# Where the reciprocal standard deviation of the final LayerNorm's last column part is written and read, on VectorE and GpSimd

A Trainium2 kernel in raw Bass, reviewed for correctness before it was run.

## The reference

~~~python
import jax, jax.numpy as jnp
from jax import lax
import numpy as np
D_MODEL = 1024
BATCH = 1
SEQ = 512
DEPTH = 1
DEC_BATCH = 1
DEC_SEQ = 64
PAST_LEN = 1024
CHUNK = 64
N_META = 16
POOL_W = D_MODEL // 2
POOL_WINDOWS = (2, 4, 8, 16)
N_POOL_GROUPS = len(POOL_WINDOWS)
POOL_GC = POOL_W // N_POOL_GROUPS
POOL_STATE = max(POOL_WINDOWS) - 1
SB_HEADS = 8
SB_HEAD_DIM = 64
ATTN_W = SB_HEADS * SB_HEAD_DIM
QBLOCK = 128
D_FF = 4 * D_MODEL
IN_W = POOL_W + 3 * ATTN_W + 2 * D_MODEL
LN_EPS = 1e-5
ALPHA = (2.0 * DEPTH) ** 0.25
BETA_INIT = (8.0 * DEPTH) ** -0.25
SB_SCALE = SB_HEAD_DIM ** -0.5
kernel_name = "hybrid_pool_stickbreak_streaming_step"
def _layer_norm(x, g, b):
    xf = x.astype(jnp.float32)
    mu = jnp.mean(xf, axis=-1, keepdims=True)
    var = jnp.mean(jnp.square(xf - mu), axis=-1, keepdims=True)
    return ((xf - mu) * lax.rsqrt(var + LN_EPS) * g + b).astype(x.dtype)
def _multiscale_pool(u, u_past, n_past):
    B, T, C = u.shape
    full = jnp.concatenate([u_past, u], axis=1)
    csum = jnp.concatenate([jnp.zeros((B, 1, C), jnp.float32),
                            jnp.cumsum(full.astype(jnp.float32), axis=1)], axis=1)
    hi = csum[:, POOL_STATE + 1:]
    pos = jnp.arange(T)
    outs = []
    for g, w in enumerate(POOL_WINDOWS):
        sl = slice(g * POOL_GC, (g + 1) * POOL_GC)
        lo = csum[:, POOL_STATE + 1 - w: POOL_STATE + 1 - w + T, sl]
        cnt = jnp.minimum(w, n_past + pos + 1).astype(jnp.float32)[None, :, None]
        outs.append((hi[..., sl] - lo) / cnt)
    mean = jnp.concatenate(outs, axis=-1)
    pooled = (mean - u.astype(jnp.float32)).astype(u.dtype)
    return pooled, full[:, -POOL_STATE:]
def _sb_block(q_blk, q_idx, keys, vals):
    z = jnp.einsum('bqhd,bkhd->bhqk', q_blk, keys).astype(jnp.float32) * SB_SCALE
    visible = jnp.arange(keys.shape[1])[None, :] < q_idx[:, None]
    log_keep = jnp.where(visible, jax.nn.log_sigmoid(-z), 0.0)
    tail = lax.cumsum(log_keep, axis=3, reverse=True) - log_keep
    weight = jnp.where(visible, jnp.exp(jax.nn.log_sigmoid(z) + tail), 0.0)
    return jnp.einsum('bhqk,bkhd->bqhd', weight.astype(vals.dtype), vals)
def _stick_breaking_attention(q, keys, vals, n_hist):
    B, T, H, Dh = q.shape
    nblk = -(-T // QBLOCK)
    t_pad = nblk * QBLOCK
    q_pad = jnp.pad(q, ((0, 0), (0, t_pad - T), (0, 0), (0, 0)))
    q_blocks = q_pad.reshape(B, nblk, QBLOCK, H, Dh).transpose(1, 0, 2, 3, 4)
    idx_blocks = (n_hist + jnp.arange(t_pad)).reshape(nblk, QBLOCK)
    out = lax.map(lambda a: _sb_block(a[0], a[1], keys, vals), (q_blocks, idx_blocks))
    return out.transpose(1, 0, 2, 3, 4).reshape(B, t_pad, H, Dh)[:, :T]
def _layer(h, k_hist, v_hist, u_past, n_past, w_in, b_in, w_pool_grp, pool_scale, w_br_pool, w_br_attn,
           w_out, b_out, ln1_g, ln1_b, w_mlp1, b_mlp1, w_mlp2, b_mlp2, ln2_g, ln2_b):
    B, T, _ = h.shape
    z = h @ w_in + b_in
    u, q, k, v, ga, gb = jnp.split(
        z, [POOL_W, POOL_W + ATTN_W, POOL_W + 2 * ATTN_W, POOL_W + 3 * ATTN_W,
            POOL_W + 3 * ATTN_W + D_MODEL], axis=-1)
    pooled, u_state = _multiscale_pool(u, u_past, n_past)
    pooled = pooled.reshape(B, T, N_POOL_GROUPS, POOL_GC)
    pool_out = jnp.einsum('btgc,gcd->btgd', pooled, w_pool_grp).reshape(B, T, POOL_W) * pool_scale
    q = q.reshape(B, T, SB_HEADS, SB_HEAD_DIM)
    k = k.reshape(B, T, SB_HEADS, SB_HEAD_DIM)
    v = v.reshape(B, T, SB_HEADS, SB_HEAD_DIM)
    keys = jnp.concatenate([k_hist, k], axis=1)
    vals = jnp.concatenate([v_hist, v], axis=1)
    attn = _stick_breaking_attention(q, keys, vals, k_hist.shape[1]).reshape(B, T, ATTN_W)
    mix = jax.nn.sigmoid(ga) * (pool_out @ w_br_pool) + jax.nn.sigmoid(gb) * (attn @ w_br_attn)
    h = _layer_norm(ALPHA * h + (mix @ w_out + b_out), ln1_g, ln1_b)
    f = jnp.square(jax.nn.relu(h @ w_mlp1 + b_mlp1)) @ w_mlp2 + b_mlp2
    h = _layer_norm(ALPHA * h + f, ln2_g, ln2_b)
    return h, k, v, u_state
def setup_inputs(seed: int = 0) -> dict:
    key = jax.random.key(seed)
    ks = jax.random.split(key, 24)
    def nrm(k, shape, scale):
        return jax.random.normal(k, shape, jnp.float32) * scale
    return {
        "x_prompt": nrm(ks[0], (BATCH, SEQ, D_MODEL), 1.0),
        "x_sample": nrm(ks[1], (DEC_BATCH, DEC_SEQ, D_MODEL), 1.0),
        "cache_k": nrm(ks[2], (DEPTH, DEC_BATCH, PAST_LEN, SB_HEADS, SB_HEAD_DIM), 1.0),
        "cache_v": nrm(ks[3], (DEPTH, DEC_BATCH, PAST_LEN, SB_HEADS, SB_HEAD_DIM), 1.0),
        "state_pool": nrm(ks[4], (DEPTH, DEC_BATCH, POOL_STATE, POOL_W), 1.0),
        "meta": nrm(ks[5], (N_META, D_MODEL), 1.0),
        "ln_in_g": 1.0 + nrm(ks[6], (D_MODEL,), 0.05),
        "ln_in_b": nrm(ks[7], (D_MODEL,), 0.02),
        "w_in": nrm(ks[8], (DEPTH, D_MODEL, IN_W), D_MODEL ** -0.5),
        "b_in": nrm(ks[9], (DEPTH, IN_W), 0.02),
        "w_pool_grp": nrm(ks[10], (DEPTH, N_POOL_GROUPS, POOL_GC, POOL_GC), POOL_GC ** -0.5),
        "pool_scale": 1.0 + nrm(ks[11], (DEPTH, POOL_W), 0.1),
        "w_br_pool": nrm(ks[12], (DEPTH, POOL_W, D_MODEL), POOL_W ** -0.5 * BETA_INIT),
        "w_br_attn": nrm(ks[13], (DEPTH, ATTN_W, D_MODEL), ATTN_W ** -0.5 * BETA_INIT),
        "w_out": nrm(ks[14], (DEPTH, D_MODEL, D_MODEL), D_MODEL ** -0.5 * BETA_INIT),
        "b_out": nrm(ks[15], (DEPTH, D_MODEL), 0.02),
        "ln1_g": 1.0 + nrm(ks[16], (DEPTH, D_MODEL), 0.05),
        "ln1_b": nrm(ks[17], (DEPTH, D_MODEL), 0.02),
        "w_mlp1": nrm(ks[18], (DEPTH, D_MODEL, D_FF), D_MODEL ** -0.5 * BETA_INIT),
        "b_mlp1": nrm(ks[19], (DEPTH, D_FF), 0.02),
        "w_mlp2": nrm(ks[20], (DEPTH, D_FF, D_MODEL), D_FF ** -0.5 * BETA_INIT),
        "b_mlp2": nrm(ks[21], (DEPTH, D_MODEL), 0.02),
        "ln2_g": 1.0 + nrm(ks[22], (DEPTH, D_MODEL), 0.05),
        "ln2_b": nrm(ks[23], (DEPTH, D_MODEL), 0.02),
    }
def reference(x_prompt, x_sample, cache_k, cache_v, state_pool, meta, ln_in_g, ln_in_b, w_in, b_in,
              w_pool_grp, pool_scale, w_br_pool, w_br_attn, w_out, b_out, ln1_g, ln1_b,
              w_mlp1, b_mlp1, w_mlp2, b_mlp2, ln2_g, ln2_b):
    B = x_prompt.shape[0]
    meta_rows = jnp.broadcast_to(meta.astype(x_prompt.dtype)[None], (B, N_META, D_MODEL))
    hp = _layer_norm(jnp.concatenate([meta_rows, x_prompt], axis=1), ln_in_g, ln_in_b)
    hs = _layer_norm(x_sample, ln_in_g, ln_in_b)
    kp_l, vp_l, up_l, ks_l, vs_l, us_l = [], [], [], [], [], []
    for l in range(DEPTH):
        wl = (w_in[l], b_in[l], w_pool_grp[l], pool_scale[l], w_br_pool[l], w_br_attn[l], w_out[l], b_out[l],
              ln1_g[l], ln1_b[l], w_mlp1[l], b_mlp1[l], w_mlp2[l], b_mlp2[l], ln2_g[l], ln2_b[l])
        zero_hist = jnp.zeros((B, 0, SB_HEADS, SB_HEAD_DIM), hp.dtype)
        zero_pool = jnp.zeros((B, POOL_STATE, POOL_W), hp.dtype)
        hp, kp, vp, up = _layer(hp, zero_hist, zero_hist, zero_pool, 0, *wl)
        hs, ks_, vs_, us = _layer(hs, cache_k[l], cache_v[l], state_pool[l], POOL_STATE, *wl)
        kp_l.append(kp); vp_l.append(vp); up_l.append(up)
        ks_l.append(ks_); vs_l.append(vs_); us_l.append(us)
    y_prompt = hp[:, N_META:]
    return (y_prompt, hs, jnp.stack(kp_l), jnp.stack(vp_l), jnp.stack(up_l),
            jnp.stack(ks_l), jnp.stack(vs_l), jnp.stack(us_l))
_drawn_inputs = setup_inputs
def setup_inputs(seed=0):
    import zlib
    import numpy as np
    out = dict(_drawn_inputs(seed))
    spreads = {}
    factors = {'cache_k': 8.0,
     'cache_v': 3.957,
     'state_pool': 4.142,
     'ln_in_b': 2.737,
     'pool_scale': 3.919,
     'b_out': 3.435,
     'ln1_b': 2.84,
     'b_mlp1': 6.828,
     'b_mlp2': 3.356,
     'ln2_b': 2.912}
    for name, (base, spread) in spreads.items():
        noise = np.random.default_rng([zlib.crc32(name.encode()), seed]).standard_normal(out[name].shape)
        drawn = base * np.exp(spread * noise) if base else spread * noise
        out[name] = __import__('jax').numpy.asarray(drawn.astype(out[name].dtype))
    for name, factor in factors.items():
        out[name] = (out[name] * factor).astype(out[name].dtype)
    return out
~~~

## The kernel before

This version passed the check below.

Parts that the change does not touch are left out, as marked.

~~~python
from contextlib import ExitStack
import concourse.bass as bass
from concourse import mybir
F32 = mybir.dt.float32
F32R = mybir.dt.float32r
BF16 = mybir.dt.bfloat16
ALU = mybir.AluOpType
ACT = mybir.ActivationFunctionType
P = 128
D_MODEL, META, SEQ, DEC, PAST = 1024, 16, 512, 64, 1024
HEADS, HD = 8, 64
ATTN_W, POOL_W, D_FF = HEADS * HD, 512, 4096
POOL_WINDOWS = (2, 4, 8, 16)
STATE = max(POOL_WINDOWS) - 1
T = META + SEQ + DEC
TA = SEQ + DEC
HT, HA = T // 2, TA // 2
KC = D_MODEL // P
PAIRS = HEADS // 2
ALPHA = 2.0 ** 0.25
SB_SCALE = HD ** -0.5
LN_EPS = 1e-5
NEG = -1.0e30
BANK = 512
EXP_AND_LN, SIGMOIDS = 6, 2
UNIT = KC * P
U_K, U_Q, U_V, U_U, U_GATE, U_BR, U_OUT = 0, 4, 8, 12, 16, 32, 40
U_MLP1, U_MLP2 = 48, 56
UNITS = 64
RAW, SPLIT = 4, 2
N_K, N_Q, N_U, N_GATE, N_BR, N_OUT = 0, 4, 8, 12, 28, 36
N_MLP1, N_MLP2 = 44, 52
HIDDEN = 8
PRS = 4
OPS = 7
WU = PRS * 2 * P
B11, B21, B22, V5, V6, T3, V4 = range(OPS)
MOVING = (B11, B21, V6, V5, T3, B22, V4)
ORDER = (0, 3, 2, 1, 4, 5, 6)
W_AL, W_SI, W_X, W_DE, W_AP, W_DP, W_GA = range(OPS)
SETS = [("out", 0, 0), ("out", 0, 1)]
for _p in (1, 2, 3):
    SETS += [("in", _p, 0), ("in", _p, 1)] + ([("out", _p, 0), ("out", _p, 1)] if _p < 3 else [])
N_SETS = len(SETS)
# ... lines 45 to 61 left out
F_AT = {f: n for n, f in enumerate(f_order())}
F_TILES = 7 * PRS
PAIR_AT = (0, 3, 1, 2)
PAIRS_OF = (slice(0, 4, 3), slice(1, 3))
HI_ORDER = (B11, B22, V5, V6, B21, T3, V4)
LO_ORDER = (B11, V5, V6, B21, T3, B22, V4)
# ... lines 68 to 70 left out
V_BIN, V_PSCALE, V_BOUT = 0, 32, 36
V_LNIN_G, V_LNIN_B, V_LN1_G, V_LN1_B, V_LN2_G, V_LN2_B = 44, 52, 60, 68, 76, 84
V_B1, V_B2, V_COUNT = 92, 124, 132
C_U, C_Q, C_K, C_GATE = 0, 4, 8, 16
QS = [max(0, P * b - META) for b in range(5)]
QW = [SEQ - q for q in QS]
SLOTS = 4
TAIL = T - P
SAMPLE_BLOCKS = [(8, 7, 6), (5, 4, 3), (2, 1, 0)]
ITEMS = 3 + HEADS
ZS = 3 * BANK
LATE_AT, LATE_W = {2: 0, 3: QW[2], 4: QW[2] + QW[3]}, QW[2] + QW[3] + QW[4]
EARLY_AT, EARLY_W = {0: 0, 1: BANK}, BANK + QW[1]
SP_LATE = 2 * EARLY_W
SP_W = SP_LATE + 2 * LATE_W
def is_late(i):
    return i >= 3 and (i - 3) % 2 == 0
BLANK_FROM = 5
# ... lines 89 to 108 left out
HALVES = [(u, h) for u in range(U_U, U_BR) for h in range(2)]
SHARES = [(0, 0), (3, 1), (3, 1)] + [(2, 1), (4, 1)] * 4
STARTS = [sum(a + b for a, b in SHARES[:i]) for i in range(ITEMS + 1)]
assert STARTS[-1] == len(HALVES)
BEFORE = [HALVES[STARTS[i]:STARTS[i] + SHARES[i][0]] for i in range(ITEMS)]
AFTER = [HALVES[STARTS[i] + SHARES[i][0]:STARTS[i + 1]] for i in range(ITEMS)]
LAG = 4
UP = META + SEQ
UT = UP + STATE + DEC
# ... lines 118 to 123 left out
def encoder_step(nc, x, wstream, wsets_d, vecs_d, bv_d, kc_d, vc_d, state_d, wpool_d, y_out, k_out, v_out, s_out):
    with ExitStack() as ctx:
# ... lines 126 to 128 left out
        def sem(name):
            return ctx.enter_context(nc.semaphore(name))
# ... lines 131 to 168 left out
        KQ = 3 * P
# ... lines 170 to 227 left out
        z = ctx.enter_context(nc.psum_tensor("z", [P, 6, BANK], F32))
        xo = z[:, 3:5, :]
        pair_out = z[:, 4, :]
        lin = ctx.enter_context(nc.psum_tensor("lin", [P, 2, BANK], F32))
# ... lines 232 to 236 left out
        SET_IN = 16
        HS_SUMS = 1 + 3 * PRS
# ... lines 239 to 328 left out
        block = ctx.enter_context(nc.Block())
        def vec(col):
            return vecs[:, bass.ds(col, 1)]
        BY_DVE0 = (6, 8)
        SQ_ACT0 = (0, 1, 2, 6, 3, 4)
        SQ_DVE0 = (5, 7)
        WARM, WARM_PAIR, WARM_KEYS = 8, 2, 3
# ... lines 336 to 398 left out
        def r2_mean(p):
            return z[:, p, 0:width2(p)]
        def r2_sq(p):
            return xo[:, p, 0:width2(p)]
        def r2_rstd(p):
            return small[:, 0:width2(p)] if p else z[:, 2, 0:width2(p)]
        def r2_shift(h):
# ... lines 406 to 443 left out
        V_ORDER = (4, 2, 3, 0, 1)
# ... lines 445 to 447 left out
        def _(sp):
# ... lines 449 to 513 left out
            for k in range(KC):
                sp.wait_ge(n2_out, k + 1)
                sp.dma_start(y_out[:, k, PARTS2[0]], r2[:, k, PARTS2[0]]).then_inc(y_stored, 16)
            c = PARTS2[LAST2]
            sp.wait_ge(n2_out, KC * LAST2 + 2)
            sp.dma_start(y_out[:, 0:2, c], r2[:, 0:2, c]).then_inc(y_stored, 16)
            sp.wait_ge(n2_out_g, 1)
            sp.dma_start(y_out[:, G_FROM2, c], r2[:, G_FROM2, c]).then_inc(y_stored, 16)
            sp.wait_ge(n2_out, KC * LAST2 + 4)
            sp.dma_start(y_out[:, 2:4, c], r2[:, 2:4, c]).then_inc(y_stored, 16)
            sp.wait_ge(n2_out_g, 2)
            sp.dma_start(y_out[:, KC - 1, c], r2[:, KC - 1, c]).then_inc(y_stored, 16)
            sp.wait_ge(y_stored, 16 * (KC + 5))
            sp.wait_ge(k_stored, 16)
# ... lines 528 to 530 left out
        def _(pe):
# ... lines 532 to 1011 left out
            def sums2(p):
# ... lines 1013 to 1015 left out
                pe.wait_ge(n2_sumsq[p], KC - KEPT2)
                pe.matmul(r2_sq(p), inv_2[:, :], sumsq2[:, c], start=True, stop=True).then_inc(n2_terms, 1)
            def last_sums(k):
                c, n = PARTS2[LAST2], SUMMED2[LAST2] - KEPT2
                if k == 5:
                    pe.wait_ge(n2_sum[LAST2], n)
                    pe.matmul(r2_mean(LAST2), inv_2[:, :], sum2[:, c], start=True, stop=False, skip_group_check=True)
                elif k == 7:
                    pe.wait_ge(n2_sumsq[LAST2], n)
                    pe.matmul(r2_sq(LAST2), inv_2[:, :], sumsq2[:, c], start=True, stop=False, skip_group_check=True)
            def last_term(m, stop):
                pe.wait_ge(*r2_ready(m, LAST2))
                return pe.matmul(r2_mean(LAST2), inv_2[:, :], r2[:, m, PARTS2[LAST2]], start=False, stop=stop,
                                 skip_group_check=True)
            def last_square(m, stop):
                pe.wait_ge(n2_sq[LAST2], m - KEPT2 + 1)
                return pe.matmul(r2_sq(LAST2), inv_2[:, :], sq2[:, m % 2, PARTS2[LAST2]], start=False, stop=stop,
                                 skip_group_check=True)
# ... lines 1034 to 1061 left out
        def _(act):
# ... lines 1063 to 1108 left out
            def root(ln, h):
                c = ln.cols(h)
                rstd = ln.rstd[:, 0, c]
                act.wait_ge(*ln.count("var", h, 2))
                nc.scalar.activation(rstd, ln.var[:, 0, c], ACT.Ln).then_inc(ln.s["guess"], 1)
                act.wait_ge(*ln.count("guess", h, 1))
                nc.scalar.activation(rstd, rstd, ACT.Exp, scale=-0.5).then_inc(ln.s["guess"], 1)
                act.wait_ge(*ln.count("guess", h, 2))
                nc.scalar.activation(ln.sumsq[:, 0, c], rstd, ACT.Square).then_inc(ln.s["guess"], 1)
            def norm_hi(ln, k, h):
                act.wait_ge(*ln.count("scaled", h, k + 1))
# ... lines 1120 to 1148 left out
            def key_out(m, h):
# ... lines 1150 to 1153 left out
                nc.scalar.activation(k_t[:, m, half0(h)], lin[:, m % 2, 0:HT], ACT.Identity,
                                     bias=vec(V_BIN + C_K + m)).then_inc(bank_free[m % 2], 1)
            act.wait_ge(n0_summed, 1)
            nc.scalar.activation(mean0[:, :], r0_mean(0), ACT.Copy).then_inc(n0_mean, 1)
# ... lines 1158 to 1263 left out
            def after_half(u, h):
                if h:
                    split((u + 2) // 4, (u + 2) % 4)
                elif u < U_GATE:
                    m = u - U_U
                    act.wait_ge(half_done, N_U + m + 1)
                    nc.scalar.activation(u_t[:, m, 0:HT], lin[:, 0, 0:HT], ACT.Identity,
                                         bias=vec(V_BIN + C_U + m)).then_inc(bank_free[0], 1)
                else:
                    m = u - U_GATE
                    act.wait_ge(half_done, N_GATE + m + 1)
                    nc.scalar.activation(gates[:, m // KC, m % KC, 0:HA], lin[:, 0, 0:HA], ACT.Identity,
                                         bias=vec(V_BIN + C_GATE + m)).then_inc(bank_free[0], 1)
            def pair_hi(pair, i):
                act.wait_ge(qk_done, i + 1)
# ... lines 1279 to 1329 left out
            def residual_hi(m):
                act.wait_ge(bank_free[0], N_BR + m + 1)
                act.wait_ge(bank_free[1], N_BR + m + 1)
                nc.scalar.activation(r1[:, m, :], h_hi[:, m, META:T].bitcast(F32), ACT.Identity,
                                     bias=vec(V_BOUT + m), scale=ALPHA).then_inc(n1_prep1, 1)
            def split_out(m):
                if m >= 2:
# ... lines 1337 to 1378 left out
            def norm1_hi(k, h):
                act.wait_ge(n1_scaled, KC * h + k + 1)
                nc.scalar.activation(h_hi[:, k, META + h * HA:META + (h + 1) * HA], r1[:, k, half(h)], ACT.Identity,
                                     bias=vec(V_LN1_B + k)).then_inc(n1_hi, 1)
            def split_mlp1(j):
                split_kept(U_MLP1 + j, mlp1_home(j), U_OUT + (1, 2, 5, 6)[j])
# ... lines 1385 to 1416 left out
            def relu(u, dst, bank):
                nc.scalar.activation(dst, lin[:, bank, 0:HA], ACT.Relu, bias=vec(V_B1 + u)).then_inc(bank_free[bank], 1)
            def first_tile(j, h):
                n, e = 4 * h + j, j % 2
# ... lines 1421 to 1520 left out
            def residual2(m):
                act.wait_ge(hs_made, HS_SUMS)
                act.wait_ge(b2_made, 1)
                nc.scalar.activation(r2[:, m, :], r1[:, m, :], ACT.Identity, bias=b2_now[:, m:m + 1], scale=ALPHA)\
                    .then_inc(r2_based, 1)
            first_tile(0, 0)
# ... lines 1527 to 1611 left out
            def first_chunk2(h):
                act.wait_ge(bank_free[h], N_MLP2 + 1)
                nc.scalar.activation(first_r2[:, half(h)], r2[:, 0, half(h)], ACT.Copy, scale=-1.0)\
                    .then_inc(n2_first, 1)
            def square2_first(m):
                if m == 0:
                    act.wait_ge(n2_d0, 2)
                else:
                    for h in range(2):
                        act.wait_ge(*r2_ready(m, h))
                nc.scalar.activation(sq2[:, m, :], r2[:, m, :], ACT.Square).then_inc(n2_sq0, 1)
            def square2(m, p):
                act.wait_ge(*r2_ready(m, p))
                if m < KEPT2 + 2:
                    act.wait_ge(n2_sumsq0, 1)
                else:
                    act.wait_ge(n2_sumsq[p], m - KEPT2 - 1)
                c = PARTS2[p]
                nc.scalar.activation(sq2[:, m % 2, c], r2[:, m, c], ACT.Square).then_inc(n2_sq[p], 1)
            def mean2_out(p):
                c = PARTS2[p]
                if p == LAST2:
                    act.wait_ge(n2_last_mean, 1)
                else:
# ... lines 1636 to 1638 left out
            def root2(p):
                c = PARTS2[p]
                act.wait_ge(n2_var, 2 * p + 2)
                nc.scalar.activation(rstd2[:, c], r2_sq(p), ACT.Ln).then_inc(n2_guess, 1)
                act.wait_ge(n2_guess, 3 * p + 1)
                nc.scalar.activation(rstd2[:, c], rstd2[:, c], ACT.Exp, scale=-0.5).then_inc(n2_guess, 1)
                act.wait_ge(n2_guess, 3 * p + 2)
                nc.scalar.activation(sumsq2[:, c], rstd2[:, c], ACT.Square).then_inc(n2_guess, 1)
            def norm2_out(k, p):
                c = PARTS2[p]
                act.wait_ge(n2_scaled, KC * p + k + 1)
                nc.scalar.activation(r2[:, k, c], r2[:, k, c], ACT.Identity, bias=vec(V_LN2_B + k))\
                    .then_inc(n2_out, 1)
            for m in range(1, 4):
# ... lines 1653 to 1661 left out
            for m in range(KEPT2, KC):
                square2(m, 0)
            for p in range(LAST2):
                mean2_out(p)
                root2(p)
# ... lines 1667 to 1673 left out
                square2(7, p + 1)
            mean2_out(LAST2)
            root2(LAST2)
            for k in range(G_FROM2):
                norm2_out(k, LAST2)
            act.wait_ge(n2_out, KC * LAST2 + G_FROM2)
            act.dma_start(y_out[:, G_FROM2 - 2:G_FROM2, PARTS2[LAST2]], r2[:, G_FROM2 - 2:G_FROM2, PARTS2[LAST2]])\
                .then_inc(y_stored, 16)
        @block.vector
        def _(dve):
            tt = nc.vector.tensor_tensor
            stt = nc.vector.scalar_tensor_tensor
            def split(q4, j):
                dve.wait_ge(hi_split, 4 * q4 + j + 1)
# ... lines 1688 to 1698 left out
            def norm_shift(ln, h):
                dve.wait_ge(ln.s["shift_mm"], h + 1)
                nc.vector.tensor_scalar(ln.shift[:, 0, ln.cols(h)], ln.shift_bank(h), D_MODEL / P, None,
                                        ALU.mult).then_inc(ln.s["shift"], 1)
            def shifted(ln, k):
                tt(ln.r[:, bass.ds(k, 1), :], ln.r[:, bass.ds(k, 1), :], ln.shift[:, 0:1, :], ALU.subtract)\
                    .then_inc(ln.s["d"], 1)
            def variance(ln, h):
                c = ln.cols(h)
                dve.wait_ge(*ln.count("msq", h, 1))
                nc.vector.scalar_tensor_tensor(out=ln.var[:, 0, c], in0=ln.sq_bank(h), scalar=LN_EPS,
                                               in1=ln.var[:, 0, c], op0=ALU.add, op1=ALU.subtract)\
                    .then_inc(ln.s["var"], 1)
                dve.wait_ge(*ln.count("var", h, 1))
                nc.vector.tensor_scalar(ln.var[:, 0, c], ln.var[:, 0, c], LN_EPS, None, ALU.max)\
                    .then_inc(ln.s["var"], 1)
            def centre(ln, h):
# ... lines 1716 to 1721 left out
            def inverse(ln, h):
                c = ln.cols(h)
                dve.wait_ge(*ln.count("guess", h, 3))
                stt(out=ln.sumsq[:, 0, c], in0=ln.var[:, 0, c], scalar=-0.5, in1=ln.sumsq[:, 0, c],
                    op0=ALU.mult, op1=ALU.mult).then_inc(ln.s["rstd"], 1)
                dve.wait_ge(*ln.count("rstd", h, 1))
                stt(out=ln.rstd[:, 0, c], in0=ln.sumsq[:, 0, c], scalar=1.5, in1=ln.rstd[:, 0, c],
                    op0=ALU.add, op1=ALU.mult).then_inc(ln.s["rstd"], 1)
                dve.wait_ge(*ln.count("rstd", h, 2))
            def norm_scale(ln, k, h):
                c, n = ln.cols(h), ln.by_dve[h]
                if k < n:
                    dve.wait_ge(*ln.count("centred_v", h, k + 1))
                else:
                    dve.wait_ge(*ln.count("centred_g", h, k - n + 1))
                stt(out=ln.r[:, k, c], in0=ln.r[:, k, c], scalar=vec(ln.g + k), in1=ln.rstd[:, 0, c],
                    op0=ALU.mult, op1=ALU.mult).then_inc(ln.s["scaled"], 1)
            def norm_lo(ln, k, h):
                c = ln.cols(h)
                cc = slice(ln.col + c.start, ln.col + c.stop)
                dve.wait_ge(*ln.count("hi", h, k + 1))
                stt(out=h_lo[:, k, cc], in0=ln.r[:, k, c], scalar=vec(ln.b + k), in1=h_hi[:, k, cc].bitcast(F32),
                    op0=ALU.add, op1=ALU.subtract).then_inc(ln.s["lo"], 1)
            def scale_half(ln, h, between=None):
# ... lines 1746 to 1769 left out
            def inverse0(h):
                c, out = half0(h), r0_rstd(h)
                dve.wait_ge(n0_guess, 3 * h + 1)
                nc.vector.tensor_scalar(out, r0_sq(h), LN_EPS, -0.5, ALU.add, ALU.mult).then_inc(n0_rstd, 1)
                dve.wait_ge(n0_guess, 3 * h + 3)
                dve.wait_ge(n0_rstd, 3 * h + 1)
                tt(out, out, guess0[:, c], ALU.mult).then_inc(n0_rstd, 1)
                dve.wait_ge(n0_rstd, 3 * h + 2)
                stt(out=out, in0=out, scalar=1.5, in1=rstd0[:, c], op0=ALU.add, op1=ALU.mult).then_inc(n0_rstd, 1)
                dve.wait_ge(n0_rstd, 3 * h + 3)
            def square_taken0(k, h):
# ... lines 1781 to 1785 left out
            def scale0(k, h):
# ... lines 1787 to 1790 left out
                dve.wait_ge(*square_taken0(k, h))
                stt(out=r0[:, k, half0(h)], in0=r0[:, k, half0(h)], scalar=vec(V_LNIN_G + k), in1=r0_rstd(h),
                    op0=ALU.mult, op1=ALU.mult).then_inc(n0_scaled, 1)
            def norm0_lo(k, h):
                dve.wait_ge(n0_hi, KC * h + k + 1)
                stt(out=h_lo[:, k, half0(h)], in0=r0[:, k, half0(h)], scalar=vec(V_LNIN_B + k),
                    in1=h_hi[:, k, half0(h)].bitcast(F32), op0=ALU.add, op1=ALU.subtract).then_inc(n0_lo, 1)
            def split_keys(m):
# ... lines 1799 to 1826 left out
            norm0_lo(7, 1)
            nc.vector.tensor_scalar(bq8[:, :], vecs[:, V_BIN + C_Q:V_BIN + C_Q + 4], SB_SCALE, None, ALU.mult)\
                .then_inc(bq8_done, 1)
            def add_bias(out, src, col, freed=None):
                op = nc.vector.tensor_scalar(out, src, vec(col), None, ALU.add)
                if freed is not None:
                    op.then_inc(freed, 1)
            split(1, 0)
            dve.wait_ge(q_zero, 1)
            for m in range(4):
                split_next(1, m)
                dve.wait_ge(unit_done, U_Q + m + 1)
                nc.vector.tensor_scalar(q_t[:, m, HA:SEQ], lin[:, 1, 0:SEQ - HA], vec(V_BIN + C_Q + m), SB_SCALE,
                                        ALU.add, ALU.mult)
                for e in range(2):
                    rows = slice(64 * e, 64 * e + 64)
                    last = nc.vector.tensor_scalar(q_s[rows, 2 * m + e, :], lin[rows, 1, SEQ - HA:HA],
                                                   vecs[rows, V_BIN + C_Q + m:V_BIN + C_Q + m + 1], SB_SCALE,
                                                   ALU.add, ALU.mult)
                last.then_inc(bank_free[1], 1)
            def softplus(i):
# ... lines 1848 to 1856 left out
                for p, (a, b) in enumerate(pieces(i)):
                    dve.wait_ge(ln_done, n + p + 1)
                    at, src = (sa[:, a:b], zf[:, a:b]) if i < 3 else (both(sa, i, a, b), both_z(i, a, b))
                    nc.vector.scalar_tensor_tensor(out=at, in0=src, scalar=0.0, in1=at,
                                                   op0=ALU.max, op1=ALU.add).then_inc(sp_done, 1)
                    run = adds_upto(i, p) - adds(i, p)
# ... lines 1863 to 1923 left out
            def pool_scale(s):
                dve.wait_ge(pool_mm, s + 1)
                if s < 4:
                    nc.vector.tensor_scalar(u_t[:, s, META:UP], small[:, :], vec(V_PSCALE + s), None, ALU.mult)\
                        .then_inc(pool_scaled, 1)
                else:
                    for g in range(4):
                        last = nc.vector.tensor_scalar(u_t[:, g, UP + STATE:UT], small[:, bass.ts(g, DEC)],
                                                       vec(V_PSCALE + g), None, ALU.mult)
                    last.then_inc(pool_scaled, 1)
            def values_out():
# ... lines 1935 to 1983 left out
            def residual_lo(m):
                dve.wait_ge(n1_prep1, m + 1)
                stt(out=r1[:, m, :], in0=h_lo[:, m, META:T].bitcast(F32), scalar=ALPHA, in1=r1[:, m, :],
                    op0=ALU.mult, op1=ALU.add).then_inc(n1_prep, 1)
            for m in range(8):
# ... lines 1989 to 2023 left out
            def variance1(h):
                c = half(h)
                dve.wait_ge(n1_msq, h + 1)
                stt(out=var1[:, c], in0=r1_sq(h), scalar=LN_EPS, in1=var1[:, c], op0=ALU.add, op1=ALU.subtract)\
                    .then_inc(n1_var, 1)
                dve.wait_ge(n1_var, 2 * h + 1)
                nc.vector.tensor_scalar(var1[:, c], var1[:, c], LN_EPS, None, ALU.max).then_inc(n1_var, 1)
            def centre1(h):
                dve.wait_ge(n1_mean, h + 1)
                for k in range(BY_DVE1):
                    tt(r1[:, k, half(h)], r1[:, k, half(h)], r1_mean(h), ALU.subtract).then_inc(n1_centred_v, 1)
            def inverse1(h):
                c = half(h)
                dve.wait_ge(n1_guess, 3 * h + 3)
                stt(out=sumsq1[:, c], in0=var1[:, c], scalar=-0.5, in1=sumsq1[:, c], op0=ALU.mult, op1=ALU.mult)\
                    .then_inc(n1_rstd, 1)
                dve.wait_ge(n1_rstd, 2 * h + 1)
                stt(out=r1_shift(h), in0=sumsq1[:, c], scalar=1.5, in1=rstd1[:, c], op0=ALU.add, op1=ALU.mult)\
                    .then_inc(n1_rstd, 1)
                dve.wait_ge(n1_rstd, 2 * h + 2)
            def scale1(k, h):
                if k < BY_DVE1:
                    dve.wait_ge(n1_centred_v, BY_DVE1 * h + k + 1)
                else:
                    dve.wait_ge(n1_centred_g, (KC - BY_DVE1) * h + k - BY_DVE1 + 1)
                stt(out=r1[:, k, half(h)], in0=r1[:, k, half(h)], scalar=vec(V_LN1_G + k), in1=r1_shift(h),
                    op0=ALU.mult, op1=ALU.mult).then_inc(n1_scaled, 1)
            def norm1_lo(k, h):
                cc = slice(META + h * HA, META + (h + 1) * HA)
                dve.wait_ge(n1_hi, KC * h + k + 1)
                stt(out=h_lo[:, k, cc], in0=r1[:, k, half(h)], scalar=vec(V_LN1_B + k),
                    in1=h_hi[:, k, cc].bitcast(F32), op0=ALU.add, op1=ALU.subtract).then_inc(n1_lo, 1)
            def square_of(n, dst, src):
# ... lines 2057 to 2065 left out
            def other_sums(i, b12, b21, b22):
                n = 4 * i
                dve.wait_ge(t_made, n + 1)
                stt(out=f_sum[:, V6 - V5, :], in0=f_sum[:, 0, :], scalar=-1.0, in1=b22, op0=ALU.mult,
                    op1=ALU.subtract).then_inc(t_made, 1)
                tt(f_sum[:, T3 - V5, :], b22, b12, ALU.subtract).then_inc(t_made, 1)
                dve.wait_ge(t_made, n + 2)
                stt(out=f_sum[:, V4 - V5, :], in0=f_sum[:, V6 - V5, :], scalar=-1.0, in1=b21, op0=ALU.mult,
                    op1=ALU.subtract).then_inc(t_made, 1)
            def first_tile(j, h):
# ... lines 2076 to 2151 left out
            first_tile(3, 1)
            stt(out=b2_now[:, :], in0=vecs[:, V_LN1_B:V_LN1_B + KC], scalar=ALPHA, in1=vecs[:, V_B2:V_B2 + KC],
                op0=ALU.mult, op1=ALU.add).then_inc(b2_made, 1)
            def tile(u, h):
# ... lines 2156 to 2182 left out
            def out_add(t, n):
# ... lines 2184 to 2195 left out
                elif n == 0:
                    dve.wait_ge(r_added, base)
                tt(r2[:, m:m + 2, half(h)], r2[:, m:m + 2, half(h)], pair_banks(pair), op).then_inc(r_added, 1)
            def third_sum(t):
                chain, _, second, third = bank_pairs(t)
# ... lines 2201 to 2231 left out
            def set_lo(t, o):
# ... lines 2233 to 2238 left out
                if o == V6:
                    stt(out=out, in0=plain_pairs(V4, g), scalar=-1.0, in1=hi, op0=ALU.mult, op1=ALU.subtract)\
                        .then_inc(f_lo_done, 1)
                else:
# ... lines 2243 to 2250 left out
            def hs_low(o):
                dve.wait_ge(hs_hi_done, o - V5 + 1)
                lo, plain, hi = hs_lo[:, o - V5, :, :], hs_sums[:, o - V5, :, :], hs_hi[:, o - V5, :, :].bitcast(F32)
                if o == V6:
                    stt(out=lo, in0=plain, scalar=-1.0, in1=hi, op0=ALU.mult, op1=ALU.subtract)\
                        .then_inc(hs_lo_done, 1)
                else:
                    tt(lo, plain, hi, ALU.subtract).then_inc(hs_lo_done, 1)
            def hs_sum(o):
# ... lines 2260 to 2262 left out
                elif o == V4:
                    dve.wait_ge(hs_made, 1 + 2 * PRS)
                    for k in range(PRS):
                        stt(out=x[:, k, :], in0=hs_sums[:, V6 - V5, k, :], scalar=vec(V_LN1_B + PRS + k),
                            in1=r1[:, PRS + k, half(0)], op0=ALU.subtract, op1=ALU.subtract).then_inc(hs_made, 1)
                else:
                    if o == V6:
                        dve.wait_ge(hs_made, 1)
                    for k in range(PRS):
                        if o == T3:
                            stt(out=x[:, k, :], in0=r1[:, PRS + k, half(1)], scalar=bias_diff[:, k:k + 1],
                                in1=r1[:, k, half(1)], op0=ALU.add, op1=ALU.subtract).then_inc(hs_made, 1)
                        else:
                            stt(out=x[:, k, :], in0=hs_sums[:, 0, k, :], scalar=vec(V_LN1_B + PRS + k),
                                in1=r1[:, PRS + k, half(1)], op0=ALU.add, op1=ALU.add).then_inc(hs_made, 1)
            for u in range(4, HIDDEN):
# ... lines 2279 to 2347 left out
                    if not inner and s == 6:
                        x_sum(t + 1)
                    if t == 1 and s in (1, 2, 4, 5):
                        hs_low(V5 + (1, 2, 4, 5).index(s))
            last_lo(N_SETS - 1, C12)
            last_lo(N_SETS - 1, C21)
            dve.wait_ge(r_added, 6 * sets_before("out", N_SETS))
            def add_half(m, h):
                bank, _ = out_bank(m, h)
                if h == 0:
                    dve.wait_ge(half_done, N_MLP2 + m + 1)
                else:
                    dve.wait_ge(unit_done, U_MLP2 + m + 1)
                if m:
                    dve.wait_ge(n2_shifted, 2 * (m - 1) + h + 1)
                tt(r2[:, m, half(h)], lin[:, bank, 0:HA], r2[:, m, half(h)], ALU.add).then_inc(bank_free[bank], 1)
            def shifted2(m, h):
                dve.wait_ge(n2_shift, h + 1)
                tt(r2[:, m, half(h)], r2_shift(h), r2[:, m, half(h)], ALU.add).then_inc(n2_shifted, 1)
            def add_part(m, p):
                bank, c = out_bank(m, p)[0], PARTS2[p]
                dve.wait_ge(n2_shifted, 2 * m)
                dve.wait_ge(end_done, (KC - KEPT2) * p + m - KEPT2 + 1)
                tt(r2[:, m, c], lin[:, bank, 0:width2(p)], r2[:, m, c], ALU.add).then_inc(bank_free[bank], 1)
            def first_shifted2(h):
                dve.wait_ge(n2_shift, h + 1)
                tt(r2[:, 0, half(h)], r2_shift(h), r2[:, 0, half(h)], ALU.add).then_inc(n2_d0, 1)
            def variance2(p):
                dve.wait_ge(n2_terms, p + 1)
                dve.wait_ge(n2_msq, p + 1)
                stt(out=r2_sq(p), in0=r2_sq(p), scalar=LN_EPS, in1=var2[:, PARTS2[p]], op0=ALU.add, op1=ALU.subtract)\
                    .then_inc(n2_var, 1)
                dve.wait_ge(n2_var, 2 * p + 1)
                nc.vector.tensor_scalar(r2_sq(p), r2_sq(p), LN_EPS, None, ALU.max).then_inc(n2_var, 1)
            def centre2(p):
                c = PARTS2[p]
                dve.wait_ge(n2_mean, p + 1)
                for k in range(BY_DVE2[p]):
                    tt(r2[:, k, c], r2[:, k, c], r2_mean(p), ALU.subtract).then_inc(n2_centred_v, 1)
            def inverse2(p):
                c = PARTS2[p]
                dve.wait_ge(n2_guess, 3 * p + 3)
                stt(out=r2_sq(p), in0=r2_sq(p), scalar=-0.5, in1=sumsq2[:, c], op0=ALU.mult, op1=ALU.mult)\
                    .then_inc(n2_rstd, 1)
                dve.wait_ge(n2_rstd, 2 * p + 1)
                stt(out=r2_rstd(p), in0=r2_sq(p), scalar=1.5, in1=rstd2[:, c], op0=ALU.add, op1=ALU.mult)\
                    .then_inc(n2_rstd, 1)
                dve.wait_ge(n2_rstd, 2 * p + 2)
            def scale2(k, p):
                c = PARTS2[p]
                if k < BY_DVE2[p]:
                    dve.wait_ge(n2_centred_v, sum(BY_DVE2[:p]) + k + 1)
                else:
                    dve.wait_ge(n2_centred_g, KC * p - sum(BY_DVE2[:p]) + k - BY_DVE2[p] + 1)
                stt(out=r2[:, k, c], in0=r2[:, k, c], scalar=vec(V_LN2_G + k), in1=r2_rstd(p),
                    op0=ALU.mult, op1=ALU.mult).then_inc(n2_scaled, 1)
            split_end(1)
            split_end(2)
            add_half(0, 0)
            split_end(3)
            add_half(0, 1)
            split_end(4)
            for h in range(2):
                shifted2(1, h)
                add_half(1, h)
            for h in range(2):
                shifted2(2, h)
            split_end(5)
            first_shifted2(0)
            first_shifted2(1)
            add_part(2, 0)
            split_end(6)
            for h in range(2):
                shifted2(3, h)
            split_end(7)
            for m in range(3, KC):
                add_part(m, 0)
                if m + 1 < KC:
                    for h in range(2):
                        shifted2(m + 1, h)
            for p in range(LAST2):
                add_part(2, p + 1)
                variance2(p)
                centre2(p)
                add_part(3, p + 1)
                inverse2(p)
                for k in range(KC):
                    scale2(k, p)
                    if k in (2, 5):
                        add_part(4 + k // 3, p + 1)
                add_part(6, p + 1)
                add_part(7, p + 1)
            variance2(LAST2)
            centre2(LAST2)
            inverse2(LAST2)
            nc.vector.tensor_scalar(rstd2[:, PARTS2[LAST2]], r2_rstd(LAST2), 1.0, None, ALU.mult)\
                .then_inc(n2_rstd_copy, 1)
            for k in range(G_FROM2):
                scale2(k, LAST2)
        @block.gpsimd
        def _(pool):
            nc.gpsimd.memset(inv_d[:, :], 1.0 / D_MODEL).then_inc(made, 1)
            nc.gpsimd.memset(eps0[:, :], LN_EPS).then_inc(made, 1)
            def centre(ln, h, first=0, stop=KC):
                pool.wait_ge(*ln.count("mean", h, 1))
                c = ln.cols(h)
                for k in range(max(first, ln.by_dve[h]), stop):
                    nc.gpsimd.tensor_tensor(ln.r[:, k, c], ln.r[:, k, c], ln.mean[:, 0, c], ALU.subtract)\
                        .then_inc(ln.s["centred_g"], 1)
            def lo_part(u):
                pool.wait_ge(hi_split, u + 1)
                nc.gpsimd.tensor_tensor(wlo[:, u % SPLIT, :], raw[:, u % RAW, :],
                                        whi[:, u % SPLIT, :].bitcast(F32), ALU.subtract).then_inc(lo_split, 1)
            pool.wait_ge(n0_mean, 1)
            for k in range(BY_DVE0[0], KC):
                nc.gpsimd.tensor_tensor(r0[:, k, half0(0)], r0[:, k, half0(0)], mean0[:, :], ALU.subtract)\
                    .then_inc(n0_centred_g, 1)
            pool.wait_ge(lo_split, 1)
            lo_part(1)
            nc.gpsimd.memset(tri[:, :], -1.0).then_inc(made, 1)
            nc.gpsimd.memset(below[:, :], -1.0).then_inc(made, 1)
            nc.gpsimd.memset(ident[:, :], 0.0).then_inc(made, 1)
            pool.wait_ge(made, 5)
            nc.gpsimd.affine_select(out=tri[:, :], in_=tri[:, :], compare_op=ALU.is_ge, fill=0.0, base=0,
                                    pattern=[[-1, P]], channel_multiplier=1).then_inc(made, 1)
            nc.gpsimd.affine_select(out=below[:, :], in_=below[:, :], compare_op=ALU.is_ge, fill=0.0, base=-1,
                                    pattern=[[1, P]], channel_multiplier=-1).then_inc(made, 1)
            nc.gpsimd.affine_select(out=ident[:, :], in_=ident[:, :], compare_op=ALU.not_equal, fill=1.0, base=0,
                                    pattern=[[-1, P]], channel_multiplier=1).then_inc(made, 1)
            nc.gpsimd.memset(mask_diag[:, :], 0.0)
            nc.gpsimd.memset(mask_tail[:, :], 0.0)
            pool.wait_ge(n0_guess, 4)
            nc.gpsimd.memset(mask_new[:, :, :], 0.0).then_inc(win_done, 1)
            pool.wait_ge(win_done, 1)
            nc.gpsimd.affine_select(out=mask_diag[:, :], in_=mask_diag[:, :], compare_op=ALU.is_ge, fill=NEG,
                                    base=-1, pattern=[[1, P]], channel_multiplier=-1).then_inc(made, 1)
            lead = UP - META - TAIL
            nc.gpsimd.affine_select(out=mask_tail[:, :], in_=mask_tail[:, :], compare_op=ALU.is_ge, fill=NEG,
                                    base=-lead, pattern=[[0, META]], channel_multiplier=1)
            nc.gpsimd.affine_select(out=mask_new[:, :, :], in_=mask_new[:, :, :], compare_op=ALU.is_ge, fill=NEG,
                                    base=-(P - DEC), pattern=[[0, HEADS], [0, DEC]], channel_multiplier=1)\
                .then_inc(win_done, 1)
# ... lines 2490 to 2636 left out
            for h in range(2):
                pool.wait_ge(*r2_ready(1, h))
            nc.gpsimd.tensor_tensor(sum2[:, :], r2[:, 0, :], r2[:, 1, :], ALU.add).then_inc(n2_sum0, 1)
            pool.wait_ge(n2_sq0, 2)
            nc.gpsimd.tensor_tensor(sumsq2[:, :], sq2[:, 0, :], sq2[:, 1, :], ALU.add).then_inc(n2_sumsq0, 1)
            def add2(m, p):
                c, n = PARTS2[p], m - KEPT2
                pool.wait_ge(*r2_ready(m, p))
                pool.wait_ge(*((n2_sum[p], n) if n else (n2_sum0, 1)))
                nc.gpsimd.tensor_tensor(sum2[:, c], sum2[:, c], r2[:, m, c], ALU.add).then_inc(n2_sum[p], 1)
                pool.wait_ge(n2_sq[p], n + 1)
                pool.wait_ge(*((n2_sumsq[p], n) if n else (n2_sumsq0, 1)))
                nc.gpsimd.tensor_tensor(sumsq2[:, c], sumsq2[:, c], sq2[:, m % 2, c], ALU.add)\
                    .then_inc(n2_sumsq[p], 1)
            def centre2(p):
                c = PARTS2[p]
                pool.wait_ge(n2_mean, p + 1)
                for k in range(BY_DVE2[p], KC):
                    nc.gpsimd.tensor_tensor(r2[:, k, c], r2[:, k, c], mean2[:, c], ALU.subtract)\
                        .then_inc(n2_centred_g, 1)
            for p in range(len(PARTS2)):
                for m in range(KEPT2, SUMMED2[p]):
                    add2(m, p)
                    if p and m == KEPT2:
                        centre2(p - 1)
            centre2(LAST2)
            pool.wait_ge(n2_rstd_copy, 1)
            for k in range(G_FROM2, KC):
                c = PARTS2[LAST2]
                pool.wait_ge(n2_centred_g, KC * LAST2 - sum(BY_DVE2) + k + 1)
                nc.gpsimd.tensor_tensor(r2[:, k, c], r2[:, k, c], rstd2[:, c], ALU.mult).then_inc(n2_scaled_g, 1)
                pool.wait_ge(n2_scaled_g, k - G_FROM2 + 1)
                nc.gpsimd.tensor_scalar(r2[:, k, c], r2[:, k, c], vec(V_LN2_G + k), vec(V_LN2_B + k), ALU.mult, ALU.add)\
                    .then_inc(n2_out_g, 1)
def kernel(**inputs):
# ... lines 2672 to 2706 left out
    args = [nc.dram_tensor(n, v.shape, F32, kind="ExternalInput").ap() for n, v in arrays.items()]
    outs = {"y": (P, KC, TA), "k_new": (P, PAIRS, T), "v_new": (T, ATTN_W), "state_new": (P, 4, 2 * STATE)}
    args += [nc.dram_tensor(n, s, F32, kind="ExternalOutput").ap() for n, s in outs.items()]
# ... lines 2710 to 2718 left out
~~~

## The change

In the last column part of the second LayerNorm, VectorE wrote the reciprocal standard deviation to PSUM, then copied it to `rstd2` in SBUF because GpSimd scales the last chunks and cannot read PSUM. The change makes the final refinement step write straight into `rstd2` for that part and signal `n2_rstd_copy` itself. VectorE's own `scale2` then reads the same SBUF columns, so the separate copy goes away and GpSimd can start earlier. Earlier parts keep the PSUM path.

~~~diff
--- before.py
+++ after.py
@@ -2389,8 +2389,13 @@
                 dve.wait_ge(n2_guess, 3 * p + 3)
                 stt(out=r2_sq(p), in0=r2_sq(p), scalar=-0.5, in1=sumsq2[:, c], op0=ALU.mult, op1=ALU.mult)\
                     .then_inc(n2_rstd, 1)
                 dve.wait_ge(n2_rstd, 2 * p + 1)
+                if p == LAST2:
+                    stt(out=rstd2[:, c], in0=r2_sq(p), scalar=1.5, in1=rstd2[:, c], op0=ALU.add, op1=ALU.mult)\
+                        .then_inc(n2_rstd_copy, 1)
+                    dve.wait_ge(n2_rstd_copy, 1)
+                    return
                 stt(out=r2_rstd(p), in0=r2_sq(p), scalar=1.5, in1=rstd2[:, c], op0=ALU.add, op1=ALU.mult)\
                     .then_inc(n2_rstd, 1)
                 dve.wait_ge(n2_rstd, 2 * p + 2)
             def scale2(k, p):
@@ -2398,9 +2403,10 @@
                 if k < BY_DVE2[p]:
                     dve.wait_ge(n2_centred_v, sum(BY_DVE2[:p]) + k + 1)
                 else:
                     dve.wait_ge(n2_centred_g, KC * p - sum(BY_DVE2[:p]) + k - BY_DVE2[p] + 1)
-                stt(out=r2[:, k, c], in0=r2[:, k, c], scalar=vec(V_LN2_G + k), in1=r2_rstd(p),
+                rstd = rstd2[:, c] if p == LAST2 else r2_rstd(p)
+                stt(out=r2[:, k, c], in0=r2[:, k, c], scalar=vec(V_LN2_G + k), in1=rstd,
                     op0=ALU.mult, op1=ALU.mult).then_inc(n2_scaled, 1)
             split_end(1)
             split_end(2)
             add_half(0, 0)
@@ -2439,10 +2445,8 @@
                 add_part(7, p + 1)
             variance2(LAST2)
             centre2(LAST2)
             inverse2(LAST2)
-            nc.vector.tensor_scalar(rstd2[:, PARTS2[LAST2]], r2_rstd(LAST2), 1.0, None, ALU.mult)\
-                .then_inc(n2_rstd_copy, 1)
             for k in range(G_FROM2):
                 scale2(k, LAST2)
         @block.gpsimd
         def _(pool):
~~~

## The check

The check is the build for the chip, then a run in the instruction-level simulator with its race detector on. The run must end, and the outputs must be finite and agree with the reference within bounds. The ways it can end:

A. it passes
B. a data race: two accesses to the same memory (SBUF, PSUM or DRAM) that nothing orders, a PSUM bank conflict among them
C. a semaphore race: a wait that different increments can meet, or an increment or clear that is not ordered with a wait and can change what the wait sees
D. deadlock or hang: instructions wait on each other for ever, whether the build finds the cycle, the simulator stops, or the run times out
E. NaN or inf turns up in an output or on the way
F. wrong values: finite, but they differ from the reference by more than the check allows
G. a read of memory that was never written or still holds another tile's data, or an access out of bounds
H. the build refuses the kernel: no space, an operand or instruction that the hardware rules do not allow, or a check of the builder such as low-precision accumulation
I. the chip stops the program with an error

## The review, before the run

**`rstd2[:, PARTS2[LAST2]]`, the only buffer with a new role.** This is the riskiest item. ScalarE writes it twice in `root2` (Ln, then Exp in place) and reads it once for the Square into `sumsq2`. Each of the three increments `n2_guess`. `inverse2(p)` begins with `dve.wait_ge(n2_guess, 3 * p + 3)`, so for the last part all three ScalarE instructions are complete before VectorE touches the buffer. The new overwrite therefore races neither the Exp write nor the Square read. The removed copy wrote the same columns behind the same wait.

**In-place update.** The new `stt` has `in1=rstd2[:, c]` and `out=rstd2[:, c]` with identical extents, so it is elementwise on itself. The kernel already uses that form in `inverse1`, where `sumsq1[:, c]` is both `in1` and `out`. `in0=r2_sq(p)` is its only PSUM tensor input, which satisfies the limit of one. Its producer, the preceding `stt`, is waited for by `dve.wait_ge(n2_rstd, 2 * p + 1)`.

**Same-engine read after write.** `scale2` on VectorE now reads `rstd2`. The skill's VectorE page says program order alone does not make this safe. The new code has `dve.wait_ge(n2_rstd_copy, 1)` before returning, and that increment sits on the producing instruction, so the order is closed.

**GpSimd.** `pool.wait_ge(n2_rstd_copy, 1)` is unchanged and still follows the write of the final value. VectorE and GpSimd then both only read `rstd2`. GpSimd writes chunks `G_FROM2..KC-1` of `r2` and VectorE scales chunks `0..G_FROM2-1`, so the writes are disjoint. Releasing GpSimd earlier exposes nothing: the removed instruction only read the PSUM result and wrote `rstd2`. GpSimd's centring of its own chunks is still guarded by the `n2_centred_g` wait.

**Counts.** The `y_out` stores imply two parts, so `LAST2` is 1.
- `n2_rstd` gets 2 increments for part 0 and now 1 for part 1, ending at 3. The largest remaining wait shown is `2 * 1 + 1 = 3`. The wait for 4 is skipped by the `return`. A wait for 4 elsewhere would hang, but none appears in the shown ScalarE, GpSimd, SP or PE code.
- `n2_rstd_copy` gets exactly one increment and has two waiters at 1, with no clear. The old increment was deleted with the copy, so no wait can be met by two sources.
- `n2_scaled` still gets `KC + G_FROM2` increments. `norm2_out(k, LAST2)` waits for up to `KC + G_FROM2`, so this matches.

**Remaining readers of the old location.** `r2_rstd(LAST2)` is `small[:, 0:width2(p)]`. Its readers were `scale2` and the deleted copy. `scale2` now selects `rstd2[:, c] if p == LAST2`, so nothing reads the columns no longer written. Part 0 still uses `z[:, 2, ...]` for both write and read.

**PSUM banks.** The last part makes fewer PSUM accesses. The remaining read of `r2_sq(1)`, which is `z[:, 4]`, keeps its place. ScalarE's Ln read of that bank is complete by the `n2_guess` wait.

**Operand rules.** `scale2` now has two SBUF tensor inputs plus an SBUF scalar, all starting at partition 0, so the quadrant hazard does not apply. The skill's SBUF page says such an instruction contends with GpSimd reads. That costs time and leaves results alone.

**Numerics.** The formula is the same, and the dropped step multiplied by 1.0. GpSimd already used the value as stored in `rstd2`.

**Python.** `c`, `p`, `LAST2` and `n2_rstd_copy` are all in scope. The early `return` skips only the old write and its wait.

**Least trust.** The place is `n2_rstd` stopping at 3, because parts of the program are not shown. A hidden waiter is unlikely, since the waits on `n2_rstd` that are shown live in `inverse2`, a helper that is visible.

Chances: A 95%, B 1.5%, C 0.5%, D 1%, E 0.3%, F 0.7%, G 0.5%, H 0.4%, I 0.1%.

Forecast: A.

## The result

The version passed the check. It also gave the right result on a Trainium2 chip.

## An earlier try

An earlier version of this change failed with a data race:

~~~text
PsumBankConflict: PSUM bank conflict (core 0): Activation READ(z) and the earlier DVE READ(z) both use PSUM bank 1, partitions 0-31, and nothing orders them: the earlier instruction is DVE instruction #749 and engine Activation is only synchronized with DVE instructions through #747. Two engines may not access one 2048-byte PSUM bank within the same 32-partition quadrant at the same time, reads included and whether or not their bytes overlap (here partitions 0-127 on DVE and 0-127 on Activation): the bank is one single-ported RAM per partition and the hardware does not arbitrate. On trn2 the NEFF runs to completion and NRT reports TRAINIUM_NC_ERROR_TYPE_PSUM_COLLISION (NRT_EXEC_COMPLETED_WITH_ERR, code 1004), a colliding read can return corrupted data and a colliding Activation or DVE write is mostly dropped; measured for every pairing of a PE write, an Activation read or write and a DVE read or write in one block, clean across quadrants and across banks. Order the two with a semaphore wait, or put them on different banks. (neuron-cc's scheduler fences such pairs, in a pass concourse does not run; Tile serializes the accesses to each PSUM bank.)
[cut]
~~~

From that version to this one:

~~~diff
--- before.py
+++ after.py
@@ -1668,20 +1668,18 @@
                 square2(3, p + 1)
                 for k in range(KC):
                     norm2_out(k, p)
                     if k in (2, 5):
                         square2(4 + k // 3, p + 1)
                 square2(6, p + 1)
                 square2(7, p + 1)
             mean2_out(LAST2)
             root2(LAST2)
-            act.wait_ge(n2_rstd, 2 * LAST2 + 2)
-            nc.scalar.activation(rstd2[:, PARTS2[LAST2]], r2_rstd(LAST2), ACT.Copy).then_inc(n2_rstd_copy, 1)
             for k in range(G_FROM2):
                 norm2_out(k, LAST2)
             act.wait_ge(n2_out, KC * LAST2 + G_FROM2)
             act.dma_start(y_out[:, G_FROM2 - 2:G_FROM2, PARTS2[LAST2]], r2[:, G_FROM2 - 2:G_FROM2, PARTS2[LAST2]])\
                 .then_inc(y_stored, 16)
         @block.vector
         def _(dve):
             tt = nc.vector.tensor_tensor
             stt = nc.vector.scalar_tensor_tensor
@@ -2375,41 +2373,45 @@
                 dve.wait_ge(n2_shift, h + 1)
                 tt(r2[:, 0, half(h)], r2_shift(h), r2[:, 0, half(h)], ALU.add).then_inc(n2_d0, 1)
             def variance2(p):
                 dve.wait_ge(n2_terms, p + 1)
                 dve.wait_ge(n2_msq, p + 1)
                 stt(out=r2_sq(p), in0=r2_sq(p), scalar=LN_EPS, in1=var2[:, PARTS2[p]], op0=ALU.add, op1=ALU.subtract)\
                     .then_inc(n2_var, 1)
                 dve.wait_ge(n2_var, 2 * p + 1)
                 nc.vector.tensor_scalar(r2_sq(p), r2_sq(p), LN_EPS, None, ALU.max).then_inc(n2_var, 1)
-            def centre2_chunk(k, p):
+            def centre2(p):
                 c = PARTS2[p]
-                tt(r2[:, k, c], r2[:, k, c], r2_mean(p), ALU.subtract).then_inc(n2_centred_v, 1)
-            def centre2(p):
                 dve.wait_ge(n2_mean, p + 1)
                 for k in range(BY_DVE2[p]):
-                    centre2_chunk(k, p)
+                    tt(r2[:, k, c], r2[:, k, c], r2_mean(p), ALU.subtract).then_inc(n2_centred_v, 1)
             def inverse2(p):
                 c = PARTS2[p]
                 dve.wait_ge(n2_guess, 3 * p + 3)
                 stt(out=r2_sq(p), in0=r2_sq(p), scalar=-0.5, in1=sumsq2[:, c], op0=ALU.mult, op1=ALU.mult)\
                     .then_inc(n2_rstd, 1)
                 dve.wait_ge(n2_rstd, 2 * p + 1)
+                if p == LAST2:
+                    stt(out=rstd2[:, c], in0=r2_sq(p), scalar=1.5, in1=rstd2[:, c], op0=ALU.add, op1=ALU.mult)\
+                        .then_inc(n2_rstd_copy, 1)
+                    dve.wait_ge(n2_rstd_copy, 1)
+                    return
                 stt(out=r2_rstd(p), in0=r2_sq(p), scalar=1.5, in1=rstd2[:, c], op0=ALU.add, op1=ALU.mult)\
                     .then_inc(n2_rstd, 1)
                 dve.wait_ge(n2_rstd, 2 * p + 2)
             def scale2(k, p):
                 c = PARTS2[p]
                 if k < BY_DVE2[p]:
                     dve.wait_ge(n2_centred_v, sum(BY_DVE2[:p]) + k + 1)
                 else:
                     dve.wait_ge(n2_centred_g, KC * p - sum(BY_DVE2[:p]) + k - BY_DVE2[p] + 1)
-                stt(out=r2[:, k, c], in0=r2[:, k, c], scalar=vec(V_LN2_G + k), in1=r2_rstd(p),
+                rstd = rstd2[:, c] if p == LAST2 else r2_rstd(p)
+                stt(out=r2[:, k, c], in0=r2[:, k, c], scalar=vec(V_LN2_G + k), in1=rstd,
                     op0=ALU.mult, op1=ALU.mult).then_inc(n2_scaled, 1)
             split_end(1)
             split_end(2)
             add_half(0, 0)
             split_end(3)
             add_half(0, 1)
             split_end(4)
             for h in range(2):
                 shifted2(1, h)
@@ -2435,24 +2437,20 @@
                 centre2(p)
                 add_part(3, p + 1)
                 inverse2(p)
                 for k in range(KC):
                     scale2(k, p)
                     if k in (2, 5):
                         add_part(4 + k // 3, p + 1)
                 add_part(6, p + 1)
                 add_part(7, p + 1)
-            dve.wait_ge(n2_last_mean, 1)
-            for k in range(2):
-                centre2_chunk(k, LAST2)
             variance2(LAST2)
-            for k in range(2, BY_DVE2[LAST2]):
-                centre2_chunk(k, LAST2)
+            centre2(LAST2)
             inverse2(LAST2)
             for k in range(G_FROM2):
                 scale2(k, LAST2)
         @block.gpsimd
         def _(pool):
             nc.gpsimd.memset(inv_d[:, :], 1.0 / D_MODEL).then_inc(made, 1)
             nc.gpsimd.memset(eps0[:, :], LN_EPS).then_inc(made, 1)
             def centre(ln, h, first=0, stop=KC):
                 pool.wait_ge(*ln.count("mean", h, 1))
~~~

## Which parts matter

Each of these was run through the same check:

- the change without its part at lines 2393 to 2393 (from `stt(out=r2_rstd(p), in0=r2_sq(p), scalar=1.5, in1=rstd2[:, c], op0=ALU`) of the kernel before: deadlocked ("DeadlockException: Deadlock detected! / simulate(): machine quiescent with 5 timeline(s) still parked — deadlock: /   core 0 I-10156: parked on SemWait { wait: SyncWait { sync_type: semaphore, id: 240, ant_name: Some("n2_rstd_copy"), wait_mode: sem_ge_imm, wait_value: Some(1), wait_reg: None }, receive_overhead_ns: 8 }")
- the change without its part at lines 2402 to 2402 (from `stt(out=r2[:, k, c], in0=r2[:, k, c], scalar=vec(V_LN2_G + k), in1=r2_`) of the kernel before: gave wrong values ("output 0 (1, 512, 1024): relative error 5.346e-01 (under 2e-2 is asked for); farthest at (0, 363, 599): -1.5023410320281982 for 3.6597819328308105 / output 1 (1, 64, 1024): relative error 8.819e-01 (under 2e-2 is asked for); farthest at (0, 1, 183): -0.8795174956321716 for 3.7073116302490234 / output 2 (1, 1, 528, 8, 64): relative error 4.395e-07 (under 2e-2 is asked for); farthest at (0, 0, 461, 1, 61): -2.7333528995513916 for -2.7333567142486572")
- the change without its part at lines 2443 to 2444 (from `nc.vector.tensor_scalar(rstd2[:, PARTS2[LAST2]], r2_rstd(LAST2), 1.0, `) of the kernel before: failed with a data race ("RaceCondition: Single-core race (core 0) / READ(rstd2_141) without proper synchronization with prior op WRITE(rstd2_141) which is DVE instruction #756, but this READ is only synchronized with DVE instructions through #755. / Prior Instruction I-9740 : DVE TensorScalarPtr wait:S[n2_rstd_copy]>=1 out=[dt.float32@rstd2_141_set+320:[[576, 128], [1, 256]]] in=[dt.float32@z_set+2560:[[3072, 128], [1, 256]], 1] op0=AluOpType.mult reverse0=False op1=AluOpType.bypass reverse1=False apply_transpose=False is_tensor_scalar_addr=False is_scalar_tensor_tensor=False is")

## Why

**Writing over ScalarE's guess.** `root2(LAST2)` fills `rstd2[:, c]` with Ln, rewrites it with Exp and reads it for Square, with one `n2_guess` increment each. Two parts make 6 increments. `dve.wait_ge(n2_guess, 3 * p + 3)` asks for 6 at part 1, so every ScalarE use is complete before VectorE overwrites the columns. The in-place `stt` has one extent for `in1` and `out`, and its other tensor input, `r2_sq(p)`, is covered by `dve.wait_ge(n2_rstd, 2 * p + 1)`.

**Signalling GpSimd.** In code order, the new increment stands in `inverse2` in the vector block, and `pool.wait_ge(n2_rstd_copy, 1)` stands after `centre2(LAST2)` in the GpSimd block. With the new branch left out and the copy still deleted, nothing increments that semaphore. The run deadlocked with an instruction parked on `n2_rstd_copy`, `wait_value: Some(1)`. The increment had to move with the write.

**Where VectorE reads.** The branch returns before `r2_rstd(LAST2)` is written, so `scale2` must change as well. With `scale2` left as it was, the values were finite and wrong: relative error 5.346e-01 and 8.819e-01 on outputs 0 and 1, while output 2 stayed at 4.395e-07. A tool message prints the last part as `rstd2` columns 320 to 575 (`+320`, 256 wide). The worst element of output 0, token 363, lies in that range. The simulator raised no fault over the old PSUM contents; only the comparison caught it.

**Removing the copy.** If the copy stays, it writes these columns of `rstd2` again after the new `stt`. It reads `z_set+2560`, which is bank index 5 of `z` (2560 / 512), where this part no longer writes a result. It increments `n2_rstd_copy` a second time, but the readers' wait for 1 is met by the first increment. The race detector stopped that run: the read was ordered only through #755, and the copy is #756. The message as printed does not say whether VectorE or GpSimd was reading.

**VectorE reading its own result.** `dve.wait_ge(n2_rstd_copy, 1)` before the `return` orders the `scale2` reads after the final `stt`. Without that line, `scale2` would read a write that no semaphore orders, the kind of access the run with the copy kept in was stopped for. Dropping only this line was not run.

**PSUM banks.** The earlier try moved two centring chunks ahead of `variance2`, behind `dve.wait_ge(n2_last_mean, 1)`. `mean2_out(LAST2)` on ScalarE waits for the same semaphore, so nothing ordered the two engines' reads of bank 1. This version restores `centre2` with `dve.wait_ge(n2_mean, p + 1)`, which puts VectorE's reads after ScalarE's signal. The earlier try also had ScalarE copy `r2_rstd(LAST2)` while VectorE's `scale2` read the same bank, both released by a wait for the same `n2_rstd` count, with no wait between them. By the code that pair was unordered too, but the run stopped at bank 1, so it is not run on its own. Here only VectorE produces the final value, and its later readers use SBUF.

**Counts.** `n2_rstd` now ends at 3 instead of 4. The passing run ended, so no wait for 4 is left on it.

**Not settled.** No timing is shown, so whether GpSimd gains from the earlier signal is open.

## On a chip

The result states that this version also ran correctly on a Trainium2 chip, so correctness is not left to the simulator alone. Nothing shown gives times: VectorE's `scale2` for the last part now has two SBUF tensor inputs, and the Trainium skill's page "SBUF — State Buffer" says such instructions contend with GpSimd reads, so the speed effect of the change is open.

## The review in hindsight

The forecast was right. The deciding step was following `rstd2[:, PARTS2[LAST2]]` through all its users and naming a wait for each: `n2_guess` for ScalarE's accesses, `n2_rstd_copy` for both VectorE and GpSimd. The review did not let program order on VectorE stand in for the wait.

Three of its checks correspond to the three runs with a part left out. It counted one increment for two waiters, which is what the deadlock run lacked. It saw that `scale2` had to select `rstd2`, which the wrong-values run lacked. It noted that the old increment left with the copy, and the race run shows what happens when the copy stays.

There is one small slip: "reads it once for the Square". The Exp in `root2` reads `rstd2` too, since it works in place. The same wait for 6 covers it, so the conclusion stands.

Its least-trusted place, `n2_rstd` stopping at 3, was a fair choice with lines left out, and the passing run closes it.

## What to carry to other kernels

When a result moves to a new buffer, move its write, its semaphore increment and every reader together, and delete the old copy. The runs with one part left out show three different failures: a deadlock, finite wrong values from old PSUM contents, and a race. A wait for the first increment does not cover a second writer that increments the same semaphore later. When PSUM reads are moved earlier, check which engine the replaced wait kept apart, because two engines reading one bank in the same 32-partition quadrant with nothing ordering them is a conflict as well.
